# A change to a kernel

A Trainium2 kernel in Tile. Each change is traced through the code before it is run; then its result is given, and at the end why.

## The inputs

From the reference program:

~~~python
D_MODEL = 1024
BATCH = 1
SEQ = 512
DEPTH = 2
CHUNK = 64
N_MIXERS = 2
N_SB_LAYERS = (DEPTH + 1) // 2
N_TM_LAYERS = DEPTH // 2
SB_HEADS = 16
SB_HEAD_DIM = D_MODEL // SB_HEADS
SB_QBLOCK = 128
TM_CHUNK = 128
TM_GROUPS = 8
TM_GROUP_DIM = D_MODEL // TM_GROUPS
D_FF = -(-8 * D_MODEL // (3 * 256)) * 256
EPS = 1e-6
kernel_name = "hybrid_stickbreak_tokenmlp_swiglu"
_drawn_inputs = setup_inputs
def setup_inputs(seed: int = 0) -> dict:
    key = jax.random.key(seed)
    ks = jax.random.split(key, 24)
    D = D_MODEL
    def nrm(k, shape, s):
        return jax.random.normal(k, shape, jnp.float32) * s
    return {
        "x": nrm(ks[0], (BATCH, SEQ, D), 1.0),
        "c": nrm(ks[1], (BATCH, D), 1.0),
        "mix_ada_w": nrm(ks[2], (DEPTH, D, 3 * D), 0.5 * D ** -0.5),
        "mix_ada_b": nrm(ks[3], (DEPTH, 3 * D), 0.02),
        "mix_pre_g": 1.0 + nrm(ks[4], (DEPTH, D), 0.02),
        "mix_post_g": 1.0 + nrm(ks[5], (DEPTH, D), 0.02),
        "sb_w_qkv": nrm(ks[6], (N_SB_LAYERS, D, 3 * D), D ** -0.5),
        "sb_w_o": nrm(ks[7], (N_SB_LAYERS, D, D), D ** -0.5),
        "tm_w_in": nrm(ks[8], (N_TM_LAYERS, D, 2 * D), D ** -0.5),
        "tm_ln_g": 1.0 + nrm(ks[9], (N_TM_LAYERS, D), 0.02),
        "tm_w_s": nrm(ks[10], (N_TM_LAYERS, TM_GROUPS, TM_CHUNK, TM_CHUNK), TM_CHUNK ** -0.5),
        "tm_b_s": 1.0 + nrm(ks[11], (N_TM_LAYERS, TM_GROUPS, TM_CHUNK), 0.02),
        "tm_w_out": nrm(ks[12], (N_TM_LAYERS, D, D), D ** -0.5),
        "ffn_ada_w": nrm(ks[13], (DEPTH, D, 3 * D), 0.5 * D ** -0.5),
        "ffn_ada_b": nrm(ks[14], (DEPTH, 3 * D), 0.02),
        "ffn_pre_g": 1.0 + nrm(ks[15], (DEPTH, D), 0.02),
        "ffn_post_g": 1.0 + nrm(ks[16], (DEPTH, D), 0.02),
        "ffn_w_gate": nrm(ks[17], (DEPTH, D, D_FF), D ** -0.5),
        "ffn_w_up": nrm(ks[18], (DEPTH, D, D_FF), D ** -0.5),
        "ffn_w_down": nrm(ks[19], (DEPTH, D_FF, D), D_FF ** -0.5),
    }
def setup_inputs(seed=0):
    import zlib
    import numpy as np
    out = dict(_drawn_inputs(seed))
    spreads = {}
    factors = {'mix_pre_g': 5.84,
     'mix_post_g': 6.536,
     'tm_ln_g': 59.49,
     'tm_b_s': 52.241,
     'ffn_pre_g': 5.039,
     'ffn_post_g': 22.288}
    for name, (base, spread) in spreads.items():
        noise = np.random.default_rng([zlib.crc32(name.encode()), seed]).standard_normal(out[name].shape)
        drawn = base * np.exp(spread * noise) if base else spread * noise
        out[name] = __import__('jax').numpy.asarray(drawn.astype(out[name].dtype))
    for name, factor in factors.items():
        out[name] = (out[name] * factor).astype(out[name].dtype)
    return out
~~~

## The kernel

This version passes the check below. Parts that the changes do not touch are left out, as marked.

~~~python
from contextlib import ExitStack
import numpy as np
import concourse.bass as bass
import concourse.tile as tile
from concourse import mybir
from concourse._compat import with_exitstack
F32 = mybir.dt.float32
F32R = mybir.dt.float32r
AF = mybir.ActivationFunctionType
ALU = mybir.AluOpType
P = 128
T = 512
NT = T // P
D = 1024
KD = D // P
DFF = 2816
KF = DFF // P
NPAIR = 8
EPS = 1e-6
@with_exitstack
def trunk(ctx: ExitStack, tc: tile.TileContext, A: dict, out: bass.AP):
    nc = tc.nc
    consts = ctx.enter_context(tc.tile_pool(name="consts", bufs=1))
    wraw = ctx.enter_context(tc.tile_pool(name="wraw", bufs=2))
    wpool = ctx.enter_context(tc.tile_pool(name="wpool", bufs=5))
    adas = ctx.enter_context(tc.tile_pool(name="adas", bufs=1))
    npool = ctx.enter_context(tc.tile_pool(name="npool", bufs=2))
    small = ctx.enter_context(tc.tile_pool(name="small", bufs=4))
    s4 = ctx.enter_context(tc.tile_pool(name="s4", bufs=28))
    dram = ctx.enter_context(tc.tile_pool(name="dram", bufs=1, space=bass.MemoryType.DRAM))
    psum = ctx.enter_context(tc.tile_pool(name="psum", bufs=1, space=bass.MemoryType.PSUM))
    uid = [0]
    last_sqrt = [None]
    last_act = [None]
    def nm(s):
        uid[0] += 1
        return f"{s}_{uid[0]}"
    def slot(dt, name, a=2, b=512):
        return s4.tile([P, a, b], dt, tag="s4", name=nm(name))
    def bank(name, tag="b"):
        return psum.tile([P, 512], F32, tag=tag, bufs=6 if tag == "b" else 2, name=nm(name))
    dve, act = nc.vector, nc.scalar
    pe = {"prev": None, "chain": False}
    def pe_op(b):
        if pe["chain"] and pe["prev"] is not None:
            order(b, pe["prev"])
        pe["prev"] = b
    def order(b, before):
        tc.add_manual_dep(
            b.ins, before.ins.name,
            mybir.DependencyInfo(mybir.DependencyClass.NoSync, mybir.DependencyReason.DATA),
            reason="order",
        )
    def mm(o, l, r, start, stop, after=None):
        b = nc.tensor.matmul(o, l, r, start=start, stop=stop, skip_group_check=True)
        pe_op(b)
        if after is not None:
            order(b, after)
    last_tp = [None]
    def transpose(o, i):
        last_tp[0] = nc.tensor.transpose(o, i, ident)
        pe_op(last_tp[0])
    def mm3(o, lh, ll, rh, rl, start, stop):
        mm(o, lh, rh, start, False)
        mm(o, lh, rl, False, False)
        mm(o, ll, rh, False, stop)
    def load(dst, src):
        nc.sync.dma_start(out=dst, in_=src)
    def split(hi, lo, src, hi_dve=False):
        if hi_dve:
            dve.tensor_copy(hi, src)
        else:
            act.activation(hi, src, AF.Copy)
        dve.tensor_tensor(lo, src, hi.bitcast(F32), ALU.subtract)
    stream = []
    got = []
    turn = [-1]
    wpools = [(wpool, 5)]
    fwork = {}
    raws = []
    def wload():
        src, a, b, key = stream[len(raws)]
        if src is None:
            raws.append(block_loads(key[1]))
            return
        raw = wraw.tile([P, a, b], F32, tag="raw", name=nm("raw"))
        load(raw[:], src)
        raws.append(raw)
    def wemit():
        n = len(got)
        src, a, b, key = stream[n]
        if len(raws) == n:
            wload()
        if src is None:
            if len(raws) == n + 1 < len(stream) and stream[n + 1][0] is None:
                wload()
            got.append(blocks(*raws[n]))
            return
        raw = raws[n]
        h, l = wtile(a, b)
        split(h[:], l[:], raw[:])
        got.append((h, l))
    def wtile(a, b):
        turn[0] = (turn[0] + 1) % sum(c for _, c in wpools)
        pool = wpools[0][0] if turn[0] < wpools[0][1] else wpools[1][0]
        return (
            pool.tile([P, a, b], F32R, tag="wh", name=nm("wh")),
            pool.tile([P, a, b], F32R, tag="wl", name=nm("wl")),
        )
    def block_loads(idx):
        x = wraw.tile([P, KD, P], F32, tag="raw", name=nm("rawx"))
        y = fwork["raw"].tile([P, KD, P], F32, tag="raw2", name=nm("rawy"))
        load(x[:], A["wx"][idx])
        load(y[:], A["wy"][idx])
        return x, y
    def blocks(xr, yr):
        fp = fwork["pool"]
        x = wtile(KD, P)
        split(x[0][:], x[1][:], xr[:])
        b21 = [fp.tile([P, 4, P], F32R, tag=f"b21{i}", name=nm("b21")) for i in range(2)]
        split(b21[0][:], b21[1][:], yr[:, 0:4, :])
        f13 = fp.tile([P, KD, P], F32, tag="f13", name=nm("f13"))
        dve.tensor_tensor(
            f13[:].rearrange("p (a k) f -> p a (k f)", a=2),
            xr[:].rearrange("p (a k) f -> p a (k f)", a=2),
            yr[:, 4:8, :].rearrange("p (a k) f -> p a (k f)", a=1).to_broadcast([P, 2, 512]),
            ALU.add,
        )
        t13 = wtile(KD, P)
        split(t13[0][:], t13[1][:], f13[:])
        f24 = fp.tile([P, KD, P], F32, tag="f24", bufs=1, name=nm("f24"))
        dve.tensor_tensor(f24[:, 0:4, :], f13[:, 0:4, :], xr[:, 4:8, :], ALU.add)
        dve.tensor_tensor(f24[:, 4:8, :], f24[:, 0:4, :], yr[:, 0:4, :], ALU.add)
        t24 = wtile(KD, P)
        split(t24[0][:], t24[1][:], f24[:])
        def half(t, i):
            return lambda k: (t[0][:, 4 * i + k, :], t[1][:, 4 * i + k, :])
        return {
            "B11": half(x, 0), "B22": half(x, 1), "B21": half(b21, 0),
            "T1": half(t13, 0), "T3": half(t13, 1), "T2": half(t24, 0), "T4": half(t24, 1),
        }
    taken = [0]
    def wget(src, look=3):
        n = taken[0]
        taken[0] += 1
        while len(got) < min(n + 1 + look, len(stream)):
            wemit()
        assert stream[n][3] == src, (stream[n][3], src)
        return got[n]
    def wadd(key, a, b, *idx):
        ap = A[key]
        stream.append((ap[idx], a, b, (key,) + idx))
    NH = 3
    NU = 5
# ... lines 155 to 164 left out
    for k in range(KD):
        wadd("wo", 1, D, k)
    for l in range(2):
        for f in range(NH):
            wadd("wgu", 8, P, l, f, 0)
            wadd("wgu", 8, P, l, f, 1)
        for f in range(NH, KF):
            stream.append((None, 0, 0, ("blocks", (l, f - NH))))
        for f in range(KF):
            wadd("wdown", 1, D, l, f)
# ... lines 175 to 184 left out
    st0 = tc.tile_pool(name="st0", bufs=1)
    stp = st0.__enter__()
    def ada0_raw(b, q):
        nk, n = (4, 256) if b < 2 else (2, 512)
        raw = stp.tile([P, nk, n], F32, tag="ra", bufs=8, name=nm("ada0"))
        load(raw[:], A["ada0s"][b, q] if b < 2 else A["ada0p"][b - 2, q])
        return raw
    cT = consts.tile([P, KD], F32, name="cT")
    load(cT[:], A["c"])
    x0, a0 = [], []
    for tt in range(NT):
        xt = slot(F32, "x0", 1, 1024)
        load(xt[:, 0, :], A["x"][tt * P : (tt + 1) * P, :])
        x0.append(xt[:, 0, :])
        if tt == 0:
            identt = consts.tile([P, P], F32, name="identt")
            load(identt[:], A["consts"][:, 0, :])
            cols = consts.tile([P, 4, KD], F32, name="cols")
            load(cols[:], A["cols"])
        elif tt == 3:
            a0.extend(ada0_raw(0, q) for q in range(2))
    wload()
    a1 = [ada0_raw(1, q) for q in range(2)]
    wload()
    ident = identt[:]
    ones_r = consts.tile([P, P], F32R, name="ones")[:]
    epsb = consts.tile([P, 1], F32, name="epsb")
    dve.memset(epsb[:], EPS)
    oneb = consts.tile([P, 1], F32, name="oneb")
    dve.memset(oneb[:], 1.0)
    sc = consts.tile([P, KD], F32, name="sc")
    last_act[0] = act.activation(sc[:], cT[:], AF.Silu)
    with tc.issue_after(last_act[0].ins):
        nc.scalar.preload_act_table_set("sqrt_and_others")
    lng = cols[:, 3, :]
    def ada_stt(acc, w, kk):
        dve.scalar_tensor_tensor(
            acc, w, sc[:, kk : kk + 1], acc, ALU.mult, ALU.add
        )
    ada = {}
    class Bg:
        def __init__(self, *parts, slots=False):
            self.slots = slots
            self.bank = lambda: bank("adaps", "p")
            self.parts = [
                (n, int(s), int(s) + (n != "G"), {"G": 2, "A": 1, "B": 0}[n]) for n, s in parts
            ]
            self.gen = self.run()
        def run(self):
            for name, at, s, part in self.parts:
                acc = slot(F32, name, 1, D)[:, 0, :]
                ada[name, at] = acc
                nc.gpsimd.memset(acc, 0.0)
                load(acc[0:1, :], A["adab"][s, part])
                for k in range(KD):
                    if self.slots:
                        raw = slot(F32, "rawada", 1, D)[:, 0, :]
                    else:
                        raw = fwork["raw"].tile([P, D], F32, tag="raw2", name=nm("rawada"))[:]
                    load(raw, A["ada"][s, part, k])
                    if self.slots:
                        yield
                    ada_stt(acc, raw, k)
                    if not self.slots:
                        yield
            for name, at, s, part in self.parts:
                acc = ada[name, at]
                if part:
                    row = A["pre_g"] if part == 1 else A["post_g"]
                    g = slot(F32, "g", 1, D)[:, 0, :]
                    load(g, row[s : s + 1, :].to_broadcast([P, D]))
                for b in range(2):
                    c = slice(b * 512, (b + 1) * 512)
                    h = adas.tile([P, 512], F32R, tag="acch", name=nm("acch"))
                    l = adas.tile([P, 512], F32R, tag="accl", name=nm("accl"))
                    split(h[:], l[:], acc[:, c])
                    yield
                    yield
                    ps = self.bank()
                    mm(ps[:], ones_r, h[:], True, False, last_tp[0])
                    mm(ps[:], ones_r, l[:], False, True)
                    if part == 0:
                        act.activation(acc[:, c], ps[:], AF.Copy)
                    elif part == 1:
                        dve.scalar_tensor_tensor(acc[:, c], ps[:], 1.0, g[:, c], ALU.add, ALU.mult)
                    else:
                        dve.tensor_tensor(acc[:, c], ps[:], g[:, c], ALU.mult)
        def step(self, n=1):
            while n and next(self.gen, self) is not self:
                n -= 1
            return n
    def rms(part, first=None):
        bias = epsb
        if first is not None:
            bias = small.tile([P, 1], F32, tag="ss", name=nm("ss"))
            dve.tensor_scalar(bias[:], first, 1.0 / D, EPS, ALU.mult, ALU.add)
        sd = small.tile([P, 1], F32, tag="sd", name=nm("sd"))
        last_sqrt[0] = act.activation(sd[:], part, AF.Sqrt, bias=bias[:], scale=1.0 / D)
        r = small.tile([P, 1], F32, tag="r", name=nm("r"))
        return sd, r
    def new_hT():
        return [
            (slot(F32R, "hTh"), slot(F32R, "hTl")) for _ in range(KD // 2)
        ]
    def hTk(hT, k, lo, n):
        h, l = hT[k // 2]
        return h[:, k % 2, lo : lo + n], l[:, k % 2, lo : lo + n]
    def hB(hT, k, lo, n):
        h, l = hT[lo // 256, k // 4]
        lo %= 256
        return h[:, k % 4, lo : lo + n], l[:, k % 4, lo : lo + n]
    def boundary(s, tt, y, xin, hT, S, tag):
        halves = [slice(0, 512), slice(512, D)]
        sq = [small.tile([P, 1], F32, tag=f"sq{hf}", name=nm("sq")) for hf in range(2)]
        t = npool.tile([P, D], F32, tag="n", name=nm("t"))
        for hf, c in enumerate(halves):
            act.activation(junk[:, c], y[hf][:], AF.Square, accum_out=sq[hf][:])
            if hf == 1:
                sd, r2 = rms(sq[1][:], sq[0][:])
            dve.tensor_tensor(t[:, c], y[hf][:], ada["G", s][:, c], ALU.mult)
        dve.reciprocal(r2[:], sd[:])
        x = xin(tt)
        if s == 3:
            for c in halves:
                dve.scalar_tensor_tensor(x[:, c], t[:, c], r2[:, 0:1], x[:, c], ALU.mult, ALU.add)
                load(out[tt * P : (tt + 1) * P, c], x[:, c])
            return
        dve.scalar_tensor_tensor(x[:], t[:], r2[:, 0:1], x[:], ALU.mult, ALU.add)
        xd[tt] = dram.tile([P, D], F32, tag=f"x{tt}", bufs=2, name=nm("xd"))
        nc.gpsimd.dma_start(out=xd[tt][:], in_=x)
        sx = small.tile([P, 1], F32, tag="sx", name=nm("sx"))
        act.activation(junk[:], x[:], AF.Square, accum_out=sx[:])
        sd, r1 = rms(sx[:])
        dve.tensor_tensor(t[:], x[:], ada["A", s], ALU.mult)
        dve.reciprocal(r1[:], sd[:])
        dve.scalar_tensor_tensor(t[:], t[:], r1[:, 0:1], ada["B", s], ALU.mult, ALU.add)
        late = []
        for q in range(2):
            ps = bank("tp", tag)
            for k in range(4):
                kk = q * 4 + k
# ... lines 326 to 338 left out
    def sums(S, tt, a):
# ... lines 340 to 345 left out
        f, g = [npool.tile([P, 2, 4, P], F32, tag="n", name=nm("fs")) for _ in range(2)]
        c0, c1 = [S["c", q][:, :, c] for q in range(2)]
        def part(n, f):
            split(S[n][0][:, :, c], S[n][1][:, :, c], f)
        dve.tensor_tensor(f[:, 0], c0, a[0], ALU.subtract)
# ... lines 351 to 358 left out
    def x_load(tt):
        t = slot(F32, "x", 1, D)[:, 0, :]
        load(t, xd[tt][:] if tt in xd else A["x"][tt * P : (tt + 1) * P, :])
        return t
    def out_proj(s, nk, get_act, wkey, J, bg, hT, nxt=(), pre=None, S=None, steps=0, bg2=None):
        last = 0 if steps else 3
        mid = min(nk - J, -(-8 * len(bg.parts) // steps) + 1) if steps else None
        yp = None
        y = [[None, None] for _ in range(NT)]
        def step(k, tt, a, w, halves=(0, 1)):
            for hf in halves:
                if k == 0 or k == mid and tt == last:
                    y[tt][hf] = bank("y", "p" if tt == last else "b")
                mm3(
                    y[tt][hf][:],
                    a[0][:, tt * P : (tt + 1) * P], a[1][:, tt * P : (tt + 1) * P],
                    w[0][:, 0, hf * 512 : (hf + 1) * 512],
                    w[1][:, 0, hf * 512 : (hf + 1) * 512],
                    k == 0 or k == mid and tt == last, k == nk - 1 or k + 1 == mid and tt == last,
                )
# ... lines 379 to 429 left out
    def sqrt_table():
        with tc.issue_after(last_act[0].ins):
            nc.scalar.preload_act_table_set("sqrt_and_others")
    bg = Bg("G0", "A0", "B0")
    b1 = consts.tile([P, KD], F32, name="b1")
    dve.tensor_scalar(b1[:], cols[:, 0, :], 1.0, None, ALU.add)
    xhT = [slot(F32, "xhT") for _ in range(4)]
    def norm0(tt):
        xt = x0[tt]
        junk = npool.tile([P, D], F32, tag="n", name=nm("junk"))
        sx = small.tile([P, 1], F32, tag="sx", name=nm("sx"))
        act.activation(junk[:], xt, AF.Square, accum_out=sx[:])
        sd, r1 = rms(sx[:])
        dve.reciprocal(r1[:], sd[:])
        dve.tensor_scalar(xt, xt, r1[:, 0:1], None, ALU.mult)
# ... lines 445 to 459 left out
    V = [[slot(F32, "V") for _ in range(2)] for _ in range(2)]
    def v_step(vb, hf, k, w):
        for part in range(2):
            v_part(vb, k, w, part)
    def v_part(vb, k, w, part):
        for tt in range(NT):
            h = hTk(hT, k, tt * P, P)[part]
            for e in range(2 - part):
                mm(
                    vb[tt][:], h, w[e][:, k % 2, :], k == 0 and part + e == 0,
                    k == KD - 1 and part == 1,
                )
    def v_evac(vb, hf):
        for tt in range(NT):
            act.activation(V[hf][tt // 2][:, tt % 2, :], vb[tt][:], AF.Copy)
    onec = oneb[:, 0:1]
    def ada0_sum(raws, n, nk, tag="acch"):
        acc = adas.tile([P, 512], F32, tag=tag, name=nm("acc"))
        nc.gpsimd.memset(acc[:, :n], 0.0)
        for q, raw in enumerate(raws):
            for k in range(nk):
                ada_stt(acc[:, :n], raw[:, k, :], q * nk + k)
        return acc
    def cols0(acc, n):
        ps = bank("ab0", "p")
        for i in range(n):
            mm(ps[:, i : i + 1], acc[:, i * P : (i + 1) * P], onec, True, True)
        return ps
    def h0(ps, i, k):
        Ac = small.tile([P, 1], F32, tag="Ac", name=nm("Ac"))
        Bc = small.tile([P, 1], F32, tag="Bc", name=nm("Bc"))
        dve.tensor_scalar(
            Ac[:], ps[:, i : i + 1], b1[:, k : k + 1], cols[:, 2, k : k + 1], ALU.add, ALU.mult
        )
        dve.tensor_scalar(Bc[:], ps[:, i + 1 : i + 2], cols[:, 1, k : k + 1], None, ALU.add)
        xk = xhT[k // 2][:, k % 2, :]
        h, l = hTk(hT, k, 0, T)
        act.activation(h, xk, AF.Identity, scale=Ac[:], bias=Bc[:])
        act.activation(xk, xk, AF.Identity, scale=Ac[:], bias=Bc[:])
        dve.tensor_tensor(l, xk, h.bitcast(F32), ALU.subtract)
    wv0, wqk0 = [], []
    def qk0_step(k):
        for w, pb in zip(wqk0, (pq0, pk0)):
            h, l = hTk(hT, k, 0, T)
            mm3(pb[:], w[0][:, k, :], w[1][:, k, :], h, l, k == 0, k == KD - 1)
# ... lines 505 to 507 left out
    acc = ada0_sum(a0, 256, 4)
    wv0.append(wget(("wv", 0, 0), 0))
    a2 = [ada0_raw(2, q) for q in range(4)]
    h0(cols0(acc, 2), 0, 0)
    acc = ada0_sum(a1, 256, 4, "accl")
    wqk0.append(wget(("wqk", 0, 0), 0))
    vb = [bank("v0") for _ in range(NT)]
    pq0, pk0 = bank("pq"), bank("pk")
    v_part(vb, 0, wv0[0], 0)
    h0(cols0(acc, 2), 0, 1)
    v_part(vb, 0, wv0[0], 1)
    wqk0.append(wget(("wqk", 0, 1), 0))
    wload()
    acc = ada0_sum(a2, 512, 2)
    for b in range(1, 4):
        if b > 1:
            v_step(vb, 0, 2 * b - 2, wv0[b - 1])
        qk0_step(2 * b - 2)
        an = [ada0_raw(b + 2, q) for q in range(4)] if b < 3 else []
        if b == 1:
            v_step(vb, 0, 1, wv0[0])
        ps = cols0(acc, 4)
        h0(ps, 0, 2 * b)
        wv0.append(wget(("wv", 0, b), 0))
        h0(ps, 2, 2 * b + 1)
        if b < 3:
            wload()
            acc = ada0_sum(an, 512, 2, ("acch", "accl")[b % 2])
        if b > 1:
# ... lines 537 to 539 left out
        v_step(vb, 0, k, wv0[3])
        qk0_step(k)
    cc = stp.tile([P, P], F32, name="cc")
    load(cc[:], A["consts"][:, 2, :])
    act.activation(ones_r, cc[:], AF.Copy)
    st0.__exit__(None, None, None)
    fwork["raw"] = ctx.enter_context(tc.tile_pool(name="wraw2", bufs=2))
    v_evac(vb, 0)
    o8 = []
    with tc.tile_pool(name="att", bufs=1) as att, tc.tile_pool(name="att2", bufs=4) as att2:
        qk = {}
        def evac_q(i, pq):
            q = slot(F32R, "q")
            act.activation(q[:, 0, :], pq[:], AF.Copy, scale=0.125)
            dve.scalar_tensor_tensor(
                q[:, 1, :], pq[:], 0.125, q[:, 0, :].bitcast(F32), ALU.mult, ALU.subtract
            )
            qk[i] = [q]
        def evac_k(i, pk):
            kt = slot(F32R, "k")
            split(kt[:, 0, :], kt[:, 1, :], pk[:])
            qk[i].append(kt)
        early = {"y": {3: [None, None], 2: [None, None]}, "w": []}
        def filler():
            for i in range(1, NPAIR):
                for e, evac in enumerate((evac_q, evac_k)):
                    pb = bank("pqk", "p")
                    w = wget(("wqk", i, e))
                    for k in range(KD):
                        h, l = hTk(hT, k, 0, T)
                        mm3(pb[:], w[0][:, k, :], w[1][:, k, :], h, l, k == 0, k == KD - 1)
                        if k == KD - 1:
                            evac(i, pb)
                        yield
            bg.step(99)
            early["w"].extend(wget(("wo", k)) for k in range(NEARLY))
            for tt, y in early["y"].items():
                tok = slice(tt * P, (tt + 1) * P)
                for k, w in enumerate(early["w"]):
                    for hf in range(2):
                        if k == 0:
                            y[hf] = bank("y", "p" if tt == 3 else "b")
                        c = slice(hf * 512, (hf + 1) * 512)
                        mm3(
                            y[hf][:], o8[k][:, 0, tok], o8[k][:, 1, tok],
                            w[0][:, 0, c], w[1][:, 0, c], k == 0, False,
                        )
                        yield
        NEARLY = 4
        FIRST = (4, 4, 6)
        FILLS = (2, 3, 2, 2, 2, 2, 3)
        LAST = (1, 2, 1, 1, 1, 1, 1), (3, 0, 2, 0, 2, 3, 0)
        fgen = filler()
        def fill(n, at=None):
            for j in range(n):
                next(fgen, None)
                if j == at:
                    bg.step(1)
        tri = att.tile([P, T + 4], F32, name="tri")
        nc.gpsimd.memset(tri[:], 0.0)
        nc.gpsimd.memset(tri[:, :1], 1.0)
        load(tri[:, 1 : P + 1], A["consts"][:, 1, :])
        left = att.tile([P, 2, T + 4], F32, name="left")
        nc.gpsimd.memset(left[:], 1.0)
        def attend(i):
            weights = {}
            vc = slice(i % 4 * P, (i % 4 + 1) * P)
            vhf = i // 4
            def layout(js):
                offs, N = {}, 0
                for j in js:
                    offs[j] = N
                    N += T - P * j
                return offs, N
            def scores(js):
                q, kt = qk[i]
                offs, N = layout(js)
                for j in js:
                    o, n = offs[j], T - P * j
                    js_ = slice(j * P, (j + 1) * P)
                    for t, (a, b) in enumerate(((0, 0), (0, 1), (1, 0))):
                        for h in range(2):
                            r = slice(64 * h, 64 * h + 64)
                            mm(
                                zb[h][:, o : o + n], q[r, a, js_], kt[r, b, j * P : T],
                                j == js[0] and t == 0, t == 2,
                            )
                wide = js[0] != 2
                g = att.tile(
                    [P, 2, T + 4 if wide else 260], F32, tag=f"ga{wide}",
                    bufs=3 if wide else 1, name=nm("ga"),
                )
                with tc.issue_after(table.ins):
                    for h in range(2):
                        last_act[0] = act.activation(g[:, h, :N], zb[h][:, :N], AF.Sigmoid, scale=-1.0)
                for h in range(2):
                    for e, j in enumerate(js):
                        o, n = offs[j], T - P * j
                        dve.tensor_tensor_scan(
                            left[:, h, o + 1 : o + e + 1 + n], g[:, h, o - e : o + n],
                            tri[:, 1 - e : n + 1], 1.0, ALU.mult, ALU.max,
                        )
                M = N + len(js) - 1
                dve.tensor_tensor(g[:, :, :M], left[:, :, :M], left[:, :, 1 : M + 1], ALU.subtract)
                for e, j in enumerate(js):
                    weights[j] = (g, offs[j] + e)
            turned = {}
            def flip(blocks, h):
                ps = tw[h]
                n = 0
                for jj, js in blocks:
                    for j in js:
                        g, o = weights[j]
                        o += (jj - j) * P
                        transpose(ps[:, n : n + P], g[:, h, o : o + P])
                        n += P
                ar = att2.tile([P, T], F32, tag="ar", name=nm("ar"))
                act.activation(ar[:, :n], ps[:, :n], AF.Copy)
                turned[blocks[0][0], h] = ar
            def values(blocks, stop):
                start = blocks is LATE
                n = 0
                for jj, js in blocks:
                    w = len(js) * P
                    for h in range(2):
                        lane = slice(64 * h, 64 * h + 64)
                        mm(
                            avs[i % 2][lane, js[0] * P : js[0] * P + w],
                            V[vhf][jj // 2][:, jj % 2, vc][:, lane],
                            turned[blocks[0][0], h][:, n : n + w],
                            start and n == 0, stop and jj == 3,
                        )
                    n += w
            def finish():
                o = slot(F32R, "o")
                o8.append(o)
                split(o[:, 0, :], o[:, 1, :], avs[i % 2][:])
            return scores, flip, values, finish
        with tc.issue_after(last_sqrt[0].ins):
            table = nc.scalar.preload_act_table_set("sigmoid_and_others")
        pe["chain"] = True
        evac_q(0, pq0)
        evac_k(0, pk0)
        B31, B2, B0 = (3, 1), (2,), (0,)
        LATE = ((2, (2,)), (3, (2, 3)))
        EARLY = ((0, (0,)), (1, (0, 1))), ((2, (0, 1)), (3, (0, 1)))
        vb = [bank("v1") for _ in range(NT)]
        zb = [bank("z") for _ in range(2)]
        bg.bank = lambda: zb[0]
        cur = attend(0)
        for k in range(KD):
            if k % 2 == 0:
                wv = wget(("wv", 1, k // 2))
            v_step(vb, 1, k, wv)
            if k in (1, 4):
                cur[0](B31 if k == 1 else B2)
            bg.step(1)
        v_evac(vb, 1)
        tw = [bank("tw") for _ in range(2)]
        avs = [bank("av") for _ in range(2)]
        fill(3, 1)
        cur[0](B0)
        for n in FIRST:
            fill(n, 1)
        for i in range(NPAIR):
            scores, flip, values, finish = cur
            more = i + 1 < NPAIR
            F = iter(FILLS if i < 6 else LAST[i - 6])
            flip(LATE, 0)
            flip(LATE, 1)
            fill(next(F))
            if more:
                cur = attend(i + 1)
                cur[0](B31)
            fill(next(F), 1)
            values(LATE, False)
            fill(next(F))
            flip(EARLY[0], 0)
            flip(EARLY[0], 1)
            fill(next(F), 1)
            if more:
                cur[0](B2)
            fill(next(F), 1)
            values(EARLY[0], False)
            flip(EARLY[1], 0)
            flip(EARLY[1], 1)
            fill(next(F))
            if more:
                cur[0](B0)
            fill(next(F), 1)
            values(EARLY[1], True)
            finish()
        for _ in fgen:
            pass
        bg.step(99)
        pe["chain"] = False
    wpool2 = ctx.enter_context(tc.tile_pool(name="wpool2", bufs=1))
    wpools.append((wpool2, 1))
    def act_split(src):
        t = slot(F32R, "as")
        split(t[:, 0, :], t[:, 1, :], src)
        return t[:, 0, :], t[:, 1, :]
    jpool = ctx.enter_context(tc.tile_pool(name="jpool", bufs=1))
    junk = jpool.tile([P, D], F32, name="junk")
    fpool = ctx.enter_context(tc.tile_pool(name="fpool", bufs=2))
    fwork["pool"] = fpool
    class Ffn:
        def __init__(self, s, li, hT, S):
            self.s, self.li, self.hT, self.S = s, li, hT, S
            self.act = []
            self.ws = {}
        def w(self, f, look):
            if f not in self.ws:
                self.ws[f] = [wget(("wgu", self.li, f, e), look) for e in range(2)]
            return self.ws[f]
        def unit(self, f, lo, n, look=3):
            w = self.w(f, look)
            g = bank("gu")
            gp, up = g[:, :n], g[:, n:]
            for pb, ww in ((gp, w[0]), (up, w[1])):
# ... lines 760 to 762 left out
            def evac():
                if f // 2 == len(self.act):
                    self.act.append(slot(F32, "act"))
                st = fpool.tile([P, 768], F32, tag="e", name=nm("silu"))
                last_act[0] = act.activation(st[:, :n], gp, AF.Silu)
                dve.tensor_tensor(
                    self.act[f // 2][:, f % 2, lo : lo + n], st[:, :n], up, ALU.mult
                )
            return evac
        def first(self):
            return [lambda f=f: self.unit(f, 0, 256, 2) for f in range(NH)]
        def seven(self, f):
            W = wget(("blocks", (self.li, f - NH)), 1)
            R1, R2, R3 = [bank(n)[:, :256] for n in ("r1", "r2", "r3")]
            S = {n: (lambda k, t=self.S[n]: (t[0][:, k, :], t[1][:, k, :])) for n in "1234"}
            S["A11"] = lambda k: hB(self.hT, k, 0, 256)
            S["A12"] = lambda k: hB(self.hT, k + 4, 0, 256)
            S["A22"] = lambda k: hB(self.hT, k + 4, 256, 256)
            def product(o, a, b, start, stop):
                for k in range(4):
                    h, l = S[a](k)
                    wh, wl = W[b](k)
                    mm3(o, wh, wl, h, l, start and k == 0, stop and k == 3)
            e = fpool.tile([P, 3, 256], F32, tag="e", name=nm("e"))
            gu = npool.tile([P, 2, T], F32, tag="n", name=nm("gu"))
            lo, hi = slice(0, 256), slice(256, T)
            s1, u1, s5 = [e[:, i, :] for i in range(3)]
            product(R1, "A11", "B11", True, False)
            act.activation(s1, R1, AF.Copy)
            product(R2, "A12", "B21", True, True)
            dve.tensor_tensor(gu[:, 0, lo], R2, s1, ALU.add)
            product(R3, "1", "T1", True, False)
            act.activation(s5, R3, AF.Copy)
            product(R1, "2", "T2", False, False)
            act.activation(u1, R1, AF.Copy)
            product(R3, "4", "B22", False, True)
            dve.tensor_tensor(gu[:, 1, lo], R3, u1, ALU.subtract)
            product(R1, "3", "T3", False, False)
            dve.tensor_tensor(gu[:, 1, hi], s5, R1, ALU.subtract)
            def rest():
                product(R1, "A22", "T4", False, True)
                act.activation(gu[:, 0, lo], gu[:, 0, lo], AF.Silu)
                last_act[0] = act.activation(gu[:, 0, hi], R1, AF.Silu)
                if f // 2 == len(self.act):
                    self.act.append(slot(F32, "act"))
                dve.tensor_tensor(
                    self.act[f // 2][:, f % 2, :], gu[:, 0, :], gu[:, 1, :], ALU.mult
                )
            return rest
        def run(self, bg0, bg, bg2, steps, nhT, nxt, nS=None):
            for f in range(NH):
                self.unit(f, 256, 256)()
            for f in range(NH, KF):
                self.seven(f)()
                if f % 3:
                    bg0.step(1)
            bg0.step(99)
            out_proj(
                self.s, KF, lambda k: act_split(self.act[k // 2][:, k % 2, :]),
                lambda k: ("wdown", self.li, k), 4, bg, nhT, nxt, None, nS, steps, bg2,
            )
# ... lines 824 to 833 left out
        def evac():
            if m // 2 == len(u4):
                u4.append(slot(F32, "u"))
            last_act[0] = act.activation(
                u4[m // 2][:, m % 2, lo : lo + n], ub[:, :n], AF.Gelu_apprx_tanh
            )
        return evac
    uw = {}
    STEPS = 2
    def u_first(hT, ms):
        ev = []
        for m in ms:
            uw[m] = wget(("win_u", m), 1)
            ev.append(u_unit(hT, m, 0, 256, uw[m]))
        return lambda: [e() for e in ev]
    def gmlp(bg, hT, nhT, nS, nxt):
        wsr = wraw.tile([P, KD, P], F32, tag="raw", name="wsr")
# ... lines 851 to 861 left out
        def v_mm(vb, tt, k, w):
            a, b = hB(hT, k, tt * P, P)
            mm3(vb[tt][:], a, b, w[0][:, k % 2, :], w[1][:, k % 2, :], k == 0, k == KD - 1)
        def v_gelu(vb, tt, hf):
            act.activation(
                vt[tt][:, 0, hf * 512 : (hf + 1) * 512], vb[tt][:], AF.Gelu_apprx_tanh
            )
# ... lines 869 to 886 left out
        st = small.tile([P, NT, 2, 6], F32, tag="bns", bufs=1, name=nm("bns"))
        mv = small.tile([P, NT, 2], F32, tag="mv", bufs=1, name=nm("mv"))
# ... lines 889 to 895 left out
        sd = small.tile([P, NT], F32, tag="sd4", bufs=1, name=nm("sd4"))
        act.activation(sd[:], mv[:, :, 1], AF.Sqrt, bias=epsb[:])
        r = small.tile([P, NT], F32, tag="r4", bufs=1, name=nm("r4"))
# ... lines 899 to 906 left out
        def mix(m):
# ... lines 908 to 915 left out
            t = fpool.tile([P, 768], F32, tag="e", name=nm("svt"))[:, :T]
# ... lines 917 to 925 left out
        pre = {"w": [], "y": {0: [None, None], 3: [None, None]}}
        def part(k):
            w = wget(("wout", k), 2)
            pre["w"].append(w)
# ... lines 930 to 961 left out
def _layout(i):
    f = np.ascontiguousarray
    def fout(w):
        m = w.shape[1] // P
        return w.reshape(KD, P, m, P).transpose(2, 1, 0, 3)
    def blocks(a, b):
        return (
            np.concatenate([a[:, :, :4], b[:, :, 4:]], 2),
            np.concatenate([a[:, :, 4:], b[:, :, :4]], 2),
        )
    def slabs(w):
        return w.reshape(-1, P, 1, w.shape[1])
    def vhalf(w):
        return w.reshape(4, 2, P, 2, 512).transpose(3, 0, 2, 1, 4)
# ... lines 976 to 991 left out
    ada, adab = [], []
# ... lines 993 to 1027 left out
def kernel(**inputs):
# ... lines 1029 to 1033 left out
    for k, v in _layout(i).items():
        arrays["in_" + k] = v
        aps[k] = nc.dram_tensor("in_" + k, v.shape, mybir.dt.from_np(v.dtype), kind="ExternalInput").ap()
    out = nc.dram_tensor("out_0", (T, D), F32, kind="ExternalOutput").ap()
# ... lines 1038 to 1042 left out
~~~

## The check

Each version is built for the chip and then run in the instruction-level simulator with its race detector on. The run must end, and the outputs must be finite and agree with the reference within bounds. A version can fail by a data race, a semaphore race, a deadlock, NaN or inf, wrong values, a read of memory that it has not written, or a refusal by the build. The simulator fills memory that was never written with NaN and refuses most reads of bytes that still belong to an earlier tile. Tile gives a tile its slot at its first write; tiles of one tag take their slots in the order in which the code first writes them, while other ready work may be reordered; a deadlock over slots is found when the kernel is built.

## Change 1, to the kernel above

~~~diff
--- before.py
+++ after.py
@@ -39,8 +39,21 @@
         return s4.tile([P, a, b], dt, tag="s4", name=nm(name))
     def bank(name, tag="b"):
         return psum.tile([P, 512], F32, tag=tag, bufs=6 if tag == "b" else 2, name=nm(name))
-    dve, act = nc.vector, nc.scalar
+    act = nc.scalar
     pe = {"prev": None, "chain": False}
+    class Written:
+        def __init__(self, engine):
+            self.engine, self.prev, self.chain = engine, None, False
+        def __getattr__(self, name):
+            f = getattr(self.engine, name)
+            def call(*a, **k):
+                b = f(*a, **k)
+                if self.chain and self.prev is not None:
+                    order(b, self.prev)
+                self.prev = b
+                return b
+            return call
+    dve = Written(nc.vector)
     def pe_op(b):
         if pe["chain"] and pe["prev"] is not None:
             order(b, pe["prev"])
@@ -97,6 +110,8 @@
             got.append(blocks(*raws[n]))
             return
         raw = raws[n]
+        if dve.chain and len(raws) == n + 1 and stream[n + 1][0] is not None:
+            wload()
         h, l = wtile(a, b)
         split(h[:], l[:], raw[:])
         got.append((h, l))
@@ -230,6 +245,13 @@
                 (n, int(s), int(s) + (n != "G"), {"G": 2, "A": 1, "B": 0}[n]) for n, s in parts
             ]
             self.gen = self.run()
+            self.todo = [(s, part, k) for _, _, s, part in self.parts for k in range(KD)]
+            self.raws = []
+        def ahead(self, n):
+            while len(self.raws) < n:
+                raw = fwork["raw"].tile([P, D], F32, tag="raw2", name=nm("rawada"))[:]
+                load(raw, A["ada"][self.todo.pop(0)])
+                self.raws.append(raw)
         def run(self):
             for name, at, s, part in self.parts:
                 acc = slot(F32, name, 1, D)[:, 0, :]
@@ -239,11 +261,11 @@
                 for k in range(KD):
                     if self.slots:
                         raw = slot(F32, "rawada", 1, D)[:, 0, :]
+                        load(raw, A["ada"][s, part, k])
+                        yield
                     else:
-                        raw = fwork["raw"].tile([P, D], F32, tag="raw2", name=nm("rawada"))[:]
-                    load(raw, A["ada"][s, part, k])
-                    if self.slots:
-                        yield
+                        self.ahead(1 + (k + 1 < KD or name != self.parts[-1][0]))
+                        raw = self.raws.pop(0)
                     ada_stt(acc, raw, k)
                     if not self.slots:
                         yield
@@ -546,18 +568,33 @@
     fwork["raw"] = ctx.enter_context(tc.tile_pool(name="wraw2", bufs=2))
     v_evac(vb, 0)
     o8 = []
-    with tc.tile_pool(name="att", bufs=1) as att, tc.tile_pool(name="att2", bufs=4) as att2:
+    with tc.tile_pool(name="att", bufs=1) as att, tc.tile_pool(name="att2", bufs=6) as att2:
         qk = {}
+        own = [slice(0, 64), slice(64, P)]
+        qlow = att.tile([P, 2, 2, T], F32R, name="qlow")
+        for h in range(2):
+            nc.gpsimd.memset(qlow[own[1 - h], :, h, :].bitcast(F32), 0.0)
         def evac_q(i, pq):
             q = slot(F32R, "q")
-            act.activation(q[:, 0, :], pq[:], AF.Copy, scale=0.125)
-            dve.scalar_tensor_tensor(
-                q[:, 1, :], pq[:], 0.125, q[:, 0, :].bitcast(F32), ALU.mult, ALU.subtract
-            )
+            for h in range(2):
+                act.activation(q[own[h], h, :], pq[own[h], :], AF.Copy, scale=0.125)
+            for h in range(2):
+                dve.scalar_tensor_tensor(
+                    qlow[own[h], i % 2, h, :], pq[own[h], :], 0.125,
+                    q[own[h], h, :].bitcast(F32), ALU.mult, ALU.subtract,
+                )
+            for h in range(2):
+                act.activation(q[own[1 - h], h, :], pq[own[h], :], AF.Copy, scale=0.125)
             qk[i] = [q]
         def evac_k(i, pk):
             kt = slot(F32R, "k")
-            split(kt[:, 0, :], kt[:, 1, :], pk[:])
+            for h in range(2):
+                act.activation(kt[own[h], h, :], pk[own[h], :], AF.Copy)
+            for h in range(2):
+                dve.tensor_tensor(
+                    kt[own[1 - h], h, :], pk[own[h], :], kt[own[h], h, :].bitcast(F32),
+                    ALU.subtract,
+                )
             qk[i].append(kt)
         early = {"y": {3: [None, None], 2: [None, None]}, "w": []}
         def filler():
@@ -571,7 +608,6 @@
                         if k == KD - 1:
                             evac(i, pb)
                         yield
-            bg.step(99)
             early["w"].extend(wget(("wo", k)) for k in range(NEARLY))
             for tt, y in early["y"].items():
                 tok = slice(tt * P, (tt + 1) * P)
@@ -587,8 +623,8 @@
                         yield
         NEARLY = 4
         FIRST = (4, 4, 6)
-        FILLS = (2, 3, 2, 2, 2, 2, 3)
-        LAST = (1, 2, 1, 1, 1, 1, 1), (3, 0, 2, 0, 2, 3, 0)
+        FILLS = ((2, 3, 2, 3, 2, 3, 1),) * 6 + ((1, 2, 1, 1, 1, 2, 1), (3, 0, 2, 0, 2, 3, 0))
+        SUMS = ((0, 1, 0, 1, 0, 0, 0),) * 6 + ((1, 1, 1, 1, 1, 1, 0), (1, 0, 1, 0, 1, 1, 0))
         fgen = filler()
         def fill(n, at=None):
             for j in range(n):
@@ -614,16 +650,18 @@
             def scores(js):
                 q, kt = qk[i]
                 offs, N = layout(js)
-                for j in js:
-                    o, n = offs[j], T - P * j
-                    js_ = slice(j * P, (j + 1) * P)
-                    for t, (a, b) in enumerate(((0, 0), (0, 1), (1, 0))):
-                        for h in range(2):
-                            r = slice(64 * h, 64 * h + 64)
-                            mm(
-                                zb[h][:, o : o + n], q[r, a, js_], kt[r, b, j * P : T],
-                                j == js[0] and t == 0, t == 2,
-                            )
+                for h in range(2):
+                    for j in js:
+                        o, n = offs[j], T - P * j
+                        js_ = slice(j * P, (j + 1) * P)
+                        mm(
+                            zb[h][:, o : o + n], q[:, h, js_], kt[:, h, j * P : T],
+                            j == js[0], False,
+                        )
+                        mm(
+                            zb[h][:, o : o + n], qlow[:, i % 2, h, js_], kt[:, h, j * P : T],
+                            False, True,
+                        )
                 wide = js[0] != 2
                 g = att.tile(
                     [P, 2, T + 4 if wide else 260], F32, tag=f"ga{wide}",
@@ -655,29 +693,28 @@
                         n += P
                 ar = att2.tile([P, T], F32, tag="ar", name=nm("ar"))
                 act.activation(ar[:, :n], ps[:, :n], AF.Copy)
-                turned[blocks[0][0], h] = ar
-            def values(blocks, stop):
-                start = blocks is LATE
-                n = 0
-                for jj, js in blocks:
-                    w = len(js) * P
-                    for h in range(2):
-                        lane = slice(64 * h, 64 * h + 64)
-                        mm(
-                            avs[i % 2][lane, js[0] * P : js[0] * P + w],
-                            V[vhf][jj // 2][:, jj % 2, vc][:, lane],
-                            turned[blocks[0][0], h][:, n : n + w],
-                            start and n == 0, stop and jj == 3,
-                        )
-                    n += w
+                turned[blocks, h] = ar
+            def values():
+                for blocks in (LATE, *EARLY):
+                    n = 0
+                    for jj, js in blocks:
+                        w = len(js) * P
+                        for h in range(2):
+                            mm(
+                                av[own[h], js[0] * P : js[0] * P + w],
+                                V[vhf][jj // 2][:, jj % 2, vc][:, own[h]],
+                                turned[blocks, h][:, n : n + w],
+                                blocks is LATE and n == 0, blocks is EARLY[1] and jj == 3,
+                            )
+                        n += w
             def finish():
                 o = slot(F32R, "o")
                 o8.append(o)
-                split(o[:, 0, :], o[:, 1, :], avs[i % 2][:])
+                split(o[:, 0, :], o[:, 1, :], av[:])
             return scores, flip, values, finish
         with tc.issue_after(last_sqrt[0].ins):
             table = nc.scalar.preload_act_table_set("sigmoid_and_others")
-        pe["chain"] = True
+        pe["chain"] = dve.chain = True
         evac_q(0, pq0)
         evac_k(0, pk0)
         B31, B2, B0 = (3, 1), (2,), (0,)
@@ -685,7 +722,7 @@
         EARLY = ((0, (0,)), (1, (0, 1))), ((2, (0, 1)), (3, (0, 1)))
         vb = [bank("v1") for _ in range(NT)]
         zb = [bank("z") for _ in range(2)]
-        bg.bank = lambda: zb[0]
+        bg.bank = None
         cur = attend(0)
         for k in range(KD):
             if k % 2 == 0:
@@ -696,43 +733,37 @@
             bg.step(1)
         v_evac(vb, 1)
         tw = [bank("tw") for _ in range(2)]
-        avs = [bank("av") for _ in range(2)]
-        fill(3, 1)
+        av = bank("av")
+        spare = bank("spare")
+        bg.bank = lambda: spare
+        fill(6, 1)
         cur[0](B0)
         for n in FIRST:
             fill(n, 1)
         for i in range(NPAIR):
             scores, flip, values, finish = cur
             more = i + 1 < NPAIR
-            F = iter(FILLS if i < 6 else LAST[i - 6])
-            flip(LATE, 0)
-            flip(LATE, 1)
-            fill(next(F))
             if more:
                 cur = attend(i + 1)
-                cur[0](B31)
-            fill(next(F), 1)
-            values(LATE, False)
-            fill(next(F))
-            flip(EARLY[0], 0)
-            flip(EARLY[0], 1)
-            fill(next(F), 1)
-            if more:
-                cur[0](B2)
-            fill(next(F), 1)
-            values(EARLY[0], False)
-            flip(EARLY[1], 0)
-            flip(EARLY[1], 1)
-            fill(next(F))
-            if more:
-                cur[0](B0)
-            fill(next(F), 1)
-            values(EARLY[1], True)
+            F = iter(zip(FILLS[i], SUMS[i]))
+            def rest():
+                n, sums = next(F)
+                fill(n)
+                bg.step(sums)
+            for group, js in zip((LATE, *EARLY), (B31, B2, B0)):
+                flip(group, 0)
+                flip(group, 1)
+                rest()
+                if more:
+                    cur[0](js)
+                rest()
+            values()
             finish()
+            rest()
         for _ in fgen:
-            pass
+            bg.step(1)
         bg.step(99)
-        pe["chain"] = False
+        pe["chain"] = dve.chain = False
     wpool2 = ctx.enter_context(tc.tile_pool(name="wpool2", bufs=1))
     wpools.append((wpool2, 1))
     def act_split(src):
~~~

### Trace

1. Hunks in the diff's order.
- `Written` wraps `nc.vector`; with `dve.chain` set, every DVE instruction is ordered behind the one written before it.
- `wemit` loads one raw tile further ahead (tag `raw`, 2 slots).
- `Bg` gets `todo`, `raws`, `ahead` (tag `raw2`, 2 slots).
- `att2` goes from 4 to 6 slots; `qlow` [P,2,2,512] is new; `evac_q` and `evac_k` use another layout.
- `bg.step(99)` leaves `filler`; `FILLS`, `LAST`, `SUMS` are new.
- `scores` uses two K=128 matmuls per block and head.
- `turned` is keyed by `blocks`; `values` runs once per pair.
- Banks: `avs` (two) becomes `av` and `spare`; `bg.bank` returns `spare`.
- The main loop is rewritten; the first fill is 6; the tail steps `bg`.

2. Does the new score product compute the same sum? Rows `own[h]` of `q[:, h]` hold the high part of q, and rows `own[1-h]` a copy of it. `kt` holds k high in `own[h]` and k low in `own[1-h]`. The first matmul gives qh·kh + qh·kl. `qlow` holds q low in `own[h]` and zeros from the gpsimd memset elsewhere, so the second adds ql·kh. All 128 rows are written. Both inputs of each DVE subtraction start at one partition. The algebra closes.

3. Is `qlow[:, i % 2]` overwritten before its readers are written? `evac_q(j)` runs at filler trip 16(j-1)+8. The last `scores` of pair j-2 is written in loop j-3, at trip 20+16(j-3)+12 = 16j-16. That precedes 16j-8, so the old bytes have been consumed in written order and Tile orders the overwrite.

4. PSUM bits of `av`: the LATE trip with n=0 starts at columns 256:384 on each 64-partition half, clearing bits over the bank in those quadrants. Later columns are overwritten first, then added to. `EARLY[1]` is the same object in the loop and the comparison. `ar` needs 3×2 = 6 tiles per pair, and there are 6 slots. Closed.

5. Space in att, bytes per partition: s4 114688, wpool 40960, wraw, wraw2 and npool 24576, adas 4096, tri/left/ga 2064+4128+12384+2080 = 20656, att2 12288, qlow 8192. This sums to 225456; the printed consts and small tiles add about 2.6 KB, giving about 228080. Active SBUF is 229376. With a 16 KiB scratch the limit would be about 212,800, but the passing version already needs about 215800 by the same count, so that reserve is not in force here. It fits narrowly.

6. Lookahead on `raw2`: `ahead(2)` keeps one raw tile and loads one more, after the `ada_stt` of the previous tile is written. Two are live and there are two slots. The last k of the last part asks for one, so `todo` never runs dry. In the FFN one slot may be held by `Bg`, but `blocks` frees the other without needing the next load. Closed. On `raw`, items n and n+1 are live: two slots.

7. Filler trips, to find where the b banks are wanted. The q/k part yields 7 pairs × 2 × 8 = 112 times. Before the loop: 6+4+4+6 = 20. Loops 0 to 5 take 2+3+2+3+2+3+1 = 16 each, so loop 6 begins after trip 20+96 = 116. Pair 7 is ready in time, since loop 5 passes 112. Trip 113 runs the four `wget(("wo", k))` and the first matmul for tt=3. Trips 113 to 120 are tt=3 on tag `p`. Trip 121 is tt=2, k=0, with `bank("y", "b")`.

8. Where does trip 121 fall? Loop 6 uses (1,2,1,1,1,2,1). After the first `rest`: 117; B31 of pair 7; second: 119; third: 120; B2; fourth: 121; fifth: 122; only then `cur[0](B0)` of pair 7. So the y matmul of trip 121 is written, and through `pe["chain"]` ordered, before the scores of B0 of pair 7.

9. Is a b bank free then? There are 6. `zb[0]` and `zb[1]` are still to be written by B0 of pair 7. `tw[0]` and `tw[1]` are needed by pair 6's EARLY[1] flips and all of pair 7's. `av` is needed by `values` of pairs 6 and 7. That is five.

10. Is `spare` already placed, since a tile takes its slot at first write? Bg steps: 8 in the v loop, 1+3 before the pair loop, and 2×6 in loops 0 to 5, making 24, exactly the 3×8 `ada_stt` yields. Loop 6 has sums 1,1,1,1,1,1,0. Step 25 splits and yields, step 26 yields, and step 27, in the third `rest`, writes `mm(ps[:], ones_r, ...)` into `spare`. That is trip 120's `rest`, before 121. `spare` is used again by the later halves and parts. All six are held.

11. So y for tt=2 waits for a bank. The earliest release is `zb` after the scores of B0 of pair 7, which the PE order places behind this very matmul. The old order was 3+14+96 = 113 at loop 6, then 114, 116, 117, 118, B2, 119, 120, B0, 121: the y bank was asked for after B0. The new counts lose that by one or more trips. This is a cycle on every schedule.

12. Second place: weight slots under `dve.chain`. `wget` with look=3 for wo2 already emits the split of wo5, while wo0 to wo4 fill all 5 slots of `wpool`. wo0 has matmuls for tt=3 and tt=2 still ahead (tokens 0 and 1 lie in `out_proj`, partly left out). The split's DVE subtraction needs wo5's slot, and every later DVE instruction, such as `finish` of pair 5, is now ordered behind it. wo0's tt=2 matmul is itself trip 121, stuck as above. Even if the bank were free, `stream` holds each wo only once, so tokens 0 and 1 must also read wo0 before its slot is free. Those matmuls need b banks, among them `av`, which `finish` of pair 7 releases with a DVE instruction behind the blocked one. In the unchained version the subtraction could merely be delayed.

13. Ranking. The wo5 slot wait is written first, at trip 113 in loop 5; the bank cycle follows at trip 121 in loop 6. Both are waits over slots closed by forced engine order, and both are found while building. The numbers, operands and bit handling looked sound, and the space sum is tight but inside. The expected result is a deadlock reported at build.

Verdict before the run: it deadlocks (chance of passing: 5 in 100).

### Result

The version deadlocked.

~~~text
DeadlockException: Deadlock detected!
Tile acch_327_1978 (needed by I-1980, InstActivation from kernel.py::86) is waiting for a slot of tag 'acch' of pool 'adas' (bufs=1); all of that tag's slots are held by acch_322_1936.
Tile rawy_455_2638 (needed by I-2640, InstDMACopy from kernel.py::81) is waiting for a slot of tag 'raw2' of pool 'wraw2' (bufs=2); all of that tag's slots are held by rawy_441_2609, rawy_443_2613.
Tile raw_313_1886 (needed by I-1887, InstDMACopy from kernel.py::81) is waiting for a slot of tag 'raw' of pool 'wraw' (bufs=2); all of that tag's slots are held by raw_307_1874, raw_310_1880.
Tile wh_311_1882 (needed by I-1884, InstActivation from kernel.py::86) is waiting for a slot of tag 'wh' of pool 'wpool' (bufs=5); all of that tag's slots are held by wh_272_1626, wh_285_1710, wh_294_1789, wh_305_1870, wh_308_1876.
If the tiles on a line above must be live at the same time, raise bufs= for their tag or give some of them another tag.
  line 1069, in kernel: with tile.TileContext(nc) as tc:
~~~

## Trying a fix

Step 12 found it: wh_311 is wo5, and wh_272, 285, 294, 305 and 308 are wo0 to wo4. The early wget calls must stop emitting at wo4. Step 11's bank cycle is a second fault, so trip 121 must follow the B0 scores of pair 7.

~~~diff
--- before.py
+++ after.py
@@ -609,5 +609,5 @@
                             evac(i, pb)
                         yield
-            early["w"].extend(wget(("wo", k)) for k in range(NEARLY))
+            early["w"].extend(wget(("wo", k), 4 - k) for k in range(NEARLY))
             for tt, y in early["y"].items():
                 tok = slice(tt * P, (tt + 1) * P)
@@ -624,5 +624,5 @@
         NEARLY = 4
         FIRST = (4, 4, 6)
-        FILLS = ((2, 3, 2, 3, 2, 3, 1),) * 6 + ((1, 2, 1, 1, 1, 2, 1), (3, 0, 2, 0, 2, 3, 0))
+        FILLS = ((2, 3, 2, 3, 2, 3, 1),) * 6 + ((1, 1, 1, 1, 0, 3, 2), (3, 0, 2, 0, 2, 3, 0))
         SUMS = ((0, 1, 0, 1, 0, 0, 0),) * 6 + ((1, 1, 1, 1, 1, 1, 0), (1, 0, 1, 0, 1, 1, 0))
         fgen = filler()
~~~

Looks 4, 3, 2, 1 all end at wo4, so wo5 is split once both chains are off. Loop 6 now reaches trip 120 before B0 and still ends at 125, so y of tt=2 takes the banks that zb releases. The pool rotation after wo5 shifts by one, with the two pools still having six slots together. The left-out lines of out_proj, the narrow space sum and the numbers of the new score layout remain risks. Chance of passing: 77 in 100.

The patched version passed the check.

The run confirms that the two hunks together pass the check; the patched version was not run on a chip. It cures the deadlock by changing what is written inside the chained stretch, and adds no order edge. It gives up the early splits of wo5 and wo6 and moves filler trips 121 and 122 behind B0. The bank hunk was not tested alone. "must stop emitting at wo4" gives the latest end; wo3 would also do.

## Why change 1 failed

Under forced engine order, a tile's wait for a slot deadlocks when a reader that must free the slot cannot run until something ordered behind the waiting instructions has run. That rule comes from the code: the order set by `Written` and `pe_op`, against `bufs=5`. In the first kernel `look=3` stood too, but DVE was unchained, so the late subtraction did not force the DVE work written after it to wait. PE was chained there already, and the fill counts put the first writes of the y banks of tt=2 after B0 of pair 7.

On a chip. The build stops while the instructions are being ordered, so no program exists and nothing reaches a chip.

The trace in hindsight. The forecast was right, and step 12 decided it. Step 3's "20+16(j-3)+12" is false at j=2: no loop -1 exists, and B0 of pair 0 is written after trip 6; the evacuation at trip 24 still follows, so the conclusion stands. Step 1 calls `FILLS`, `LAST` and `SUMS` new, but only `SUMS` is: `FILLS` is rewritten as one row per pair, and `LAST` is folded into it. The later counts use the right rows.

Step 12's argument about tokens 0 and 1 rests on the left-out part of `out_proj`. The cycle closes without it: the `spare` matmul of step 10 needs a split whose subtraction is behind the blocked one, and it is written before trip 121, which wo0 still needs.

Step 11's bank cycle recounts correctly, but the message lists no PSUM wait, so no run showed it by itself. The patched version keeps the buffers of step 5, so that space doubt is settled.

To carry over. When a change forces an engine's written order, check for each prefetched tile whether a reader that must release its slot depends, through forced order or data, on work ordered behind the instructions that wait for the slot, and recount where each shifted filler trip first asks for a bank.
